# A change to a kernel

A Trainium2 kernel in raw Bass for eight cores. Each change is traced through the code before it is run; then its result is given, and at the end why.

## The inputs

From the reference program:

~~~python
D_MODEL = 1024
BATCH = 8
SEQ = 2048
DEPTH = 4
DEC_BATCH = 128
DEC_SEQ = 4
PAST_LEN = 16384
PAGE_SIZE = 128
N_MIXERS = 2
N_CONV = (DEPTH + 1) // 2
N_POOL = DEPTH // 2
CONV_W = 3
POOL_WINDOWS = (2, 4, 8, 16)
N_POOL_GROUPS = len(POOL_WINDOWS)
POOL_GROUP = D_MODEL // N_POOL_GROUPS
POOL_HIST = max(POOL_WINDOWS) - 1
D_FF = 2816
N_NORMS = 6
EPS = 1e-6
kernel_name = "macaron_conv_pool_hybrid_step"
def setup_inputs(seed: int = 0) -> dict:
    key = jax.random.key(seed)
    ks = jax.random.split(key, 14)
    f32 = jnp.float32
    nrm = lambda k, shape, sc: jax.random.normal(k, shape, f32) * sc
    return {
        "x_prompt": nrm(ks[0], (BATCH, SEQ, D_MODEL), 1.0),
        "x_sample": nrm(ks[1], (DEC_BATCH, DEC_SEQ, D_MODEL), 1.0),
        "state_conv": nrm(ks[2], (N_CONV, DEC_BATCH, CONV_W - 1, D_MODEL), 1.0),
        "state_pool": nrm(ks[3], (N_POOL, DEC_BATCH, POOL_HIST, D_MODEL), 1.0),
        "norm_gains": 1.0 + nrm(ks[4], (DEPTH, N_NORMS, D_MODEL), 0.1),
        "ffn_w_gate": nrm(ks[5], (DEPTH, 2, D_MODEL, D_FF), D_MODEL ** -0.5),
        "ffn_w_up": nrm(ks[6], (DEPTH, 2, D_MODEL, D_FF), D_MODEL ** -0.5),
        "ffn_w_down": nrm(ks[7], (DEPTH, 2, D_FF, D_MODEL), D_FF ** -0.5),
        "conv_w_in": nrm(ks[8], (N_CONV, D_MODEL, 3 * D_MODEL), D_MODEL ** -0.5),
        "conv_kernel": nrm(ks[9], (N_CONV, CONV_W, D_MODEL), CONV_W ** -0.5),
        "conv_w_out": nrm(ks[10], (N_CONV, D_MODEL, D_MODEL), D_MODEL ** -0.5),
        "pool_w_group": nrm(ks[11], (N_POOL, N_POOL_GROUPS, POOL_GROUP, POOL_GROUP), POOL_GROUP ** -0.5),
        "pool_scale": 1.0 + nrm(ks[12], (N_POOL, D_MODEL), 0.1),
    }
~~~

## The kernel

This version passes the check below. Parts that the changes do not touch are left out, as marked.

~~~python
import collections
import numpy as np
import concourse.bass as bass
import concourse.mybir as mybir
from concourse.bass_utils import run_bass_kernel_spmd
F32 = mybir.dt.float32
BF16 = mybir.dt.bfloat16
AF = mybir.ActivationFunctionType
ALU = mybir.AluOpType
D = 1024
DFF = 2816
NCH = 8
NFC = 22
SEQ = 2048
NSQ = 16
NSM = NSQ * 4
NTOK = SEQ + NSM
TS = 424
NT = 5
LAST = NT - 1
NPL = SEQ - LAST * TS
HIST = 15
SW = NSQ * 19
RING = 8
SLOTW = 3072
NXS = 2
NACC = 5
EPS = 1e-6
N_CORES = 8
N_LAYERS = 4
N_SLOTS = 4 * 44 + 2 * 11 + 2 * 1
TW = NCH * TS
TABLE_NS = 1283.0
def mm_ns(w):
    return 2.4 + w / 2.4
def dve_ns(n):
    return 160.0 + n / 0.96
def act_ns(n):
    return 172.0 + n / 1.2
def pool_ns(n):
    return 154.0 + 2.27 * n
class Prog:
    def __init__(self, nc):
        self.nc = nc
        self.eng = {}
        for name in ("pe", "act", "dve", "pool", "sp"):
            self.eng[name] = dict(sem=nc.alloc_semaphore("s_" + name), count=0, waited={}, ops=[])
        self.lastw = {}
        self.readers = {}
        self.dma_cnt = {}
        self.final_tokens = {}
        self.free = {n: 0.0 for n in self.eng}
        self.est_w = collections.defaultdict(float)
        self.est_r = collections.defaultdict(float)
        self.table = "silu"
    def dma_sem(self, name):
        s = self.nc.alloc_semaphore(name)
        self.dma_cnt[s.num] = 0
        return s
    def ready(self, reads, writes):
        t = 0.0
        for r in reads:
            t = max(t, self.est_w[r])
        for w in writes:
            t = max(t, self.est_w[w], self.est_r[w])
        return t
    def op(self, eng, fn, reads=(), writes=(), cost=500.0, dma_sem=None, final=False, table=None):
        e = self.eng[eng]
        deps = {}
        def add(tok):
            if tok is None:
                return
            k = tok[0].num
            if k not in deps or deps[k][1] < tok[1]:
                deps[k] = tok
        for r in reads:
            add(self.lastw.get(r))
        for w in writes:
            add(self.lastw.get(w))
            for tok in self.readers.get(w, {}).values():
                add(tok)
        waits = []
        for k, (sem, val) in deps.items():
            if eng == "pe" and sem is e["sem"]:
                continue
            if e["waited"].get(k, 0) >= val:
                continue
            e["waited"][k] = val
            waits.append((sem, val))
        if dma_sem is not None:
            self.dma_cnt[dma_sem.num] += 16
            tok = (dma_sem, self.dma_cnt[dma_sem.num])
            inc = (dma_sem, 16)
        else:
            e["count"] += 1
            tok = (e["sem"], e["count"])
            inc = (e["sem"], 1)
        e["ops"].append((waits, fn, inc))
        start = max(self.free[eng], self.ready(reads, writes))
        if table is not None and table != self.table:
            self.table = table
            start = max(self.free[eng] + TABLE_NS, start)
        if dma_sem is not None:
            self.free[eng] = start + 60.0
        else:
            self.free[eng] = start + cost
        end = start + cost + 60.0
        for r in reads:
            self.readers.setdefault(r, {})[tok[0].num] = tok
            self.est_r[r] = max(self.est_r[r], end)
        for w in writes:
            self.lastw[w] = tok
            self.readers[w] = {}
            self.est_w[w] = end
            self.est_r[w] = 0.0
        if final:
            self.final_tokens[tok[0].num] = tok
        return tok
    def emit(self):
        nc = self.nc
        finals = list(self.final_tokens.values())
        class FirstWait:
            def __init__(self, h):
                self._h = h
                self._pend = None
            def __getattr__(self, name):
                attr = getattr(self._h, name)
                if not callable(attr):
                    return attr
                def g(*a, **k):
                    ins = attr(*a, **k)
                    if self._pend is not None and hasattr(ins, "_wait_ge"):
                        s_, v_ = self._pend
                        self._pend = None
                        ins._wait_ge(s_, v_)
                    return ins
                return g
        def replay(name, h):
            px = FirstWait(h)
            for waits, fn, inc in self.eng[name]["ops"]:
                for s, v in waits[:-1]:
                    h.wait_ge(s, v)
                px._pend = waits[-1] if waits else None
                ins = fn(px)
                assert px._pend is None
                ins.then_inc(inc[0], inc[1])
        with nc.Block() as block:
            @block.tensor
            def _(h):
                replay("pe", h)
            @block.scalar
            def _(h):
                replay("act", h)
            @block.vector
            def _(h):
                replay("dve", h)
            @block.gpsimd
            def _(h):
                replay("pool", h)
            @block.sync
            def _(h):
                replay("sp", h)
                for s, v in finals:
                    h.wait_ge(s, v)
class Chain:
    def __init__(self):
        self.items = collections.deque()
    def op(self, eng, fn, reads=(), writes=(), **kw):
        self.items.append(("ops", [(eng, fn, list(reads), list(writes), kw)]))
    def group(self, ops):
        self.items.append(("ops", ops))
    def mark(self, m):
        self.items.append(("mark", m))
    def need(self, m):
        self.items.append(("need", m))
    def call(self, fn):
        self.items.append(("call", fn))
class Sched:
    SLACK = {"pe": 0.0, "act": 900.0, "dve": 1100.0, "pool": 1500.0, "sp": 4000.0}
    AHEAD = {"pe": -300.0, "act": 300.0, "dve": 300.0, "pool": 600.0, "sp": 6000.0}
    def __init__(self, P):
        self.P = P
        self.chains = []
        self.done = set()
        self.floor = 0.0
    def now(self):
        return max(self.P.free["pe"], self.floor)
    def step(self, ch, forced):
        P = self.P
        kind, what = ch.items[0]
        if kind == "mark":
            self.done.add(what)
        elif kind == "need":
            if what not in self.done:
                return False
        elif kind == "call":
            what()
        else:
            if not forced:
                eng, fn, reads, writes, kw = what[0]
                now = self.now()
                if P.ready(reads, writes) > now + self.AHEAD[eng]:
                    return False
                if eng != "pe" and P.free[eng] > now + self.SLACK[eng]:
                    return False
            for eng, fn, reads, writes, kw in what:
                P.op(eng, fn, reads, writes, **kw)
        ch.items.popleft()
        return True
    def pump(self):
        for ch in self.chains:
            while ch.items and self.step(ch, False):
                pass
        self.chains = [c for c in self.chains if c.items]
    def force(self):
        for ch in self.chains:
            if not ch.items:
                continue
            kind, what = ch.items[0]
            if kind == "need" and what not in self.done:
                continue
            self.floor = max(self.floor, self.start_of(ch))
            assert self.step(ch, True)
            self.pump()
            return
        assert False, [c.items[0] for c in self.chains if c.items]
    def require(self, marker):
        self.pump()
        while marker not in self.done:
            self.force()
    def flush(self):
        self.pump()
        while self.chains:
            self.force()
def build_program():
    nc = bass.Bass("TRN2", target_bir_lowering=False)
    P = Prog(nc)
    S = Sched(P)
    x_in = nc.dram_tensor("x_in", [NT, 128, TW], F32, kind="ExternalInput").ap()
    sconv = nc.dram_tensor("sconv", [2, 128, NCH * NSQ * 2], F32, kind="ExternalInput").ap()
    spool = nc.dram_tensor("spool", [2, 128, NCH * SW], F32, kind="ExternalInput").ap()
    sold = nc.dram_tensor("sold", [2, NSQ, HIST, D], F32, kind="ExternalInput").ap()
    wstream = nc.dram_tensor("wstream", [N_SLOTS, 128, SLOTW], F32, kind="ExternalInput").ap()
    params_d = nc.dram_tensor("params", [128, 256], F32, kind="ExternalInput").ap()
    y_o = nc.dram_tensor("y_o", [NT, 128, TW], F32, kind="ExternalOutput").ap()
    cs_p = nc.dram_tensor("cs_p", [2, 128, NCH * 2], F32, kind="ExternalOutput").ap()
    cs_s = nc.dram_tensor("cs_s", [2, 128, NCH * NSQ * 2], F32, kind="ExternalOutput").ap()
    ps_p = nc.dram_tensor("ps_p", [2, 128, NCH * HIST], F32, kind="ExternalOutput").ap()
    ps_n = nc.dram_tensor("ps_n", [2, 128, NCH * NSM], F32, kind="ExternalOutput").ap()
    ps_old = nc.dram_tensor("ps_old", [2, NSQ, HIST - 4, D], F32, kind="ExternalOutput").ap()
    xd = nc.dram_tensor("xd", [NT, 128, TW], F32, kind="Internal").ap()
    hT = nc.alloc_sbuf_tensor("hT", [128, NT, NCH, TS], BF16)
    acc = nc.alloc_sbuf_tensor("acc", [128, NACC, TW], F32)
    accb = acc.bitcast(BF16).reshape([128, NACC, 2, NCH, TS])
    acc4 = acc.reshape([128, NACC, NCH, TS])
    xs = nc.alloc_sbuf_tensor("xs", [128, NXS, NCH, TS], F32)
    ring = nc.alloc_sbuf_tensor("ring", [128, RING, SLOTW], BF16)
    gt = nc.alloc_sbuf_tensor("gt", [128, 2, 4, TS], BF16)
    sa = nc.alloc_sbuf_tensor("sa", [128, 2, TS], F32)
    rs = nc.alloc_sbuf_tensor("rs", [128, NXS, TS], F32)
    params = nc.alloc_sbuf_tensor("params_sb", [128, 256], F32)
    ones_bf = nc.alloc_sbuf_tensor("ones_bf", [128, 128], BF16)
    epst = nc.alloc_sbuf_tensor("epst", [128, 2], F32)
    ZW = 2 + NPL + NSQ * 6
    zfw = nc.alloc_sbuf_tensor("zf", [128, 2 * ZW], F32)
    zf = [zfw[:, i * ZW:(i + 1) * ZW] for i in range(2)]
    tb = nc.alloc_sbuf_tensor("tb", [128, 2, TS], F32)
    zc = nc.alloc_sbuf_tensor("zc", [128, NCH, 2], F32)
    chist = nc.alloc_sbuf_tensor("chist", [128, NCH, NSQ * 2], F32)
    poolh = nc.alloc_sbuf_tensor("poolh", [128, NCH, HIST], F32)
    pw = nc.alloc_sbuf_tensor("pw", [128, 2048], BF16)
    samp = nc.alloc_sbuf_tensor("samp", [128, NCH * NSM], F32)
    psamp = samp[:, :].rearrange("p (c k) -> p c k", c=NCH)
    csamp = samp[:, 0:NCH * NSQ * 2].rearrange("p (c k) -> p c k", c=NCH)
    invc = nc.alloc_sbuf_tensor("invc", [128, 4, 16], F32)
    tmpf = nc.alloc_sbuf_tensor("tmpf", [128, 2, 16], F32)
    psa = [nc.alloc_psum_tensor(f"psa{i}", [128, 512], F32) for i in range(4)]
    pso = [nc.alloc_psum_tensor(f"pso{i}", [128, 512], F32) for i in range(3)]
    pss = nc.alloc_psum_tensor("pss", [128, 512], F32)
    ring_sem = [P.dma_sem(f"ring{i}") for i in range(RING)]
    xl_sem = [P.dma_sem(f"xl{i}") for i in range(NXS)]
    xst_sem = [P.dma_sem(f"xst{i}") for i in range(NXS)]
    us_sem = [P.dma_sem(f"us{i}") for i in range(2)]
    misc_sem = P.dma_sem("misc")
    chist_sem = P.dma_sem("chist")
# ... lines 286 to 292 left out
    def next_psa():
        i = cnt["psa"] % 4
        cnt["psa"] += 1
        return i
    def next_pso():
        i = cnt["pso"] % 3
        cnt["pso"] += 1
        return i
    SUBS = []
# ... lines 302 to 305 left out
    HALVES = [tuple(range((NT + 1) // 2)), tuple(range((NT + 1) // 2, NT))]
    LATE = [tuple(range(NT // 2)), tuple(range(NT // 2, NT))]
# ... lines 308 to 312 left out
    for si, (kind, l, s_) in enumerate(SUBS):
# ... lines 314 to 322 left out
    def issue_slots(upto):
        while ws["issued"] < min(upto, len(order)):
            i = ws["issued"]
            s = i % RING
            P.op("pool", lambda g, s=s, i=i: g.dma_start(out=ring[:, s, :], in_=wstream[order[i]]),
                 writes=[("slot", s)], dma_sem=ring_sem[s], cost=9000.0)
            ws["issued"] += 1
    def release(idxs):
        ws["rel"].update(idxs)
        while ws["ptr"] in ws["rel"]:
            ws["rel"].discard(ws["ptr"])
            ws["ptr"] += 1
        issue_slots(ws["ptr"] + RING)
    acc_free = collections.deque(range(NACC))
    acc_n = {"freed": 0, "taken": 0}
    def acc_take():
        if not acc_free:
            S.require(("accfree", acc_n["freed"]))
        return acc_free.popleft()
    def acc_give(a):
        acc_free.append(a)
        S.done.add(("accfree", acc_n["freed"]))
        acc_n["freed"] += 1
    def akeys(a, lo=0, hi=TW):
        return [("acc", a, c) for c in range(lo // TS, (hi - 1) // TS + 1)]
    def hkeys(t, cs=range(NCH)):
        return [("h", c, t) for c in cs]
    def xkeys(s, cs=range(NCH)):
        return [("xs", s, c) for c in cs]
    def gcol(l, n, c):
        return (l * 6 + n) * 8 + c
    def v4(ap):
        return ap.rearrange("p (s k) -> p s k", k=4)
    def npr_of(t):
        return TS if t < LAST else NPL
    def wid(t):
        return TS if t < LAST else NPL + NSM
    P.op("sp", lambda h: h.dma_start(out=params[:], in_=params_d), writes=[("params",)], dma_sem=misc_sem, cost=3000.0)
    P.op("dve", lambda v: v.memset(ones_bf[:], 1.0), writes=[("ones",)], cost=100.0)
    P.op("dve", lambda v: v.memset(epst[:, 0:1], EPS), writes=[("eps",)], cost=100.0)
# ... lines 363 to 369 left out
    amap = {}
    def ch_square(ch, src_fn, skeys_fn, t):
        w = wid(t)
        for half in range(2):
            cs = range(half * 4, half * 4 + 4)
            ch.op("act", lambda a, half=half: a.activation(out=hT[:, t, half * 4:half * 4 + 4, 0:w], in_=src_fn(half), func=AF.Square),
                  reads=skeys_fn(cs), writes=hkeys(t, cs), cost=act_ns(4 * w))
    def ch_stats(ch, t, s, half):
        w = wid(t)
        def f(pe):
            for c in range(NCH):
                mm = pe.matmul(pss[:, 0:w], lhsT=ones_bf[:], rhs=hT[:, t, c, 0:w], start=(c == 0), stop=(c == NCH - 1))
            return mm
        sc = (4.0 if half else 1.0) / D
        ei = 1 if half else 0
        ch.group([
            ("pe", f, hkeys(t) + [("ones",)], [("pss",)], dict(cost=8 * mm_ns(w))),
            ("act", lambda a: a.activation(out=pss[:, 0:w], in_=pss[:, 0:w], func=AF.Ln, scale=sc, bias=epst[:, ei:ei + 1]),
             [("pss",), ("eps",)], [("pss",)], dict(cost=act_ns(w) + 65.0, table="lnexp")),
            ("act", lambda a: a.activation(out=rs[:, s, 0:w], in_=pss[:, 0:w], func=AF.Exp, scale=-0.5),
             [("pss",)], [("rs", s)], dict(cost=act_ns(w), table="lnexp")),
        ])
    def ch_post(ch, l, n, t, s, a_of, half, split):
        w = wid(t)
        ch_square(ch, lambda hf: acc4[:, a_of(), hf * 4:hf * 4 + 4, 0:w], lambda cs: [("accof", t, c) for c in cs], t)
        ch_stats(ch, t, s, half)
        for hf in range(2):
            for c in range(hf * 4, hf * 4 + 4):
                gc_ = gcol(l, n, c)
                ch.op("dve", lambda v, c=c, gc_=gc_: v.scalar_tensor_tensor(
                    out=acc4[:, a_of(), c, 0:w], in0=acc4[:, a_of(), c, 0:w], scalar=params[:, gc_:gc_ + 1], in1=rs[:, s, 0:w],
                    op0=ALU.mult, op1=ALU.mult),
                    reads=[("accof", t, c), ("rs", s), ("params",)], writes=[("accof", t, c)], cost=dve_ns(w) + 40.0)
            cs = range(hf * 4, hf * 4 + 4)
            eng = "dve" if (split and hf == 1) else "pool"
            ch.op(eng, lambda g_, hf=hf: g_.tensor_tensor(
                out=xs[:, s, hf * 4:hf * 4 + 4, 0:w], in0=xs[:, s, hf * 4:hf * 4 + 4, 0:w], in1=acc4[:, a_of(), hf * 4:hf * 4 + 4, 0:w], op=ALU.add),
                reads=xkeys(s, cs) + [("accof", t, c) for c in cs], writes=xkeys(s, cs), cost=dve_ns(4 * w) if eng == "dve" else pool_ns(4 * w))
    def ch_pre(ch, l, n, t, s):
        w = wid(t)
        ch_square(ch, lambda hf: xs[:, s, hf * 4:hf * 4 + 4, 0:w], lambda cs: xkeys(s, cs), t)
        ch_stats(ch, t, s, False)
        for c in range(NCH):
            gc_ = gcol(l, n, c)
            ch.op("dve", lambda v, c=c, gc_=gc_: v.scalar_tensor_tensor(
                out=hT[:, t, c, 0:w], in0=xs[:, s, c, 0:w], scalar=params[:, gc_:gc_ + 1], in1=rs[:, s, 0:w],
                op0=ALU.mult, op1=ALU.mult),
                reads=[("xs", s, c), ("rs", s), ("params",)], writes=[("h", c, t)], cost=dve_ns(w) + 40.0)
    def ch_pool(ch, l, si, t, s, a_of):
        j = l // 2
        npr = npr_of(t)
        W = HIST + npr
        UW = 2 * W
        smp = t == LAST
        U = [0, UW] if not smp else [0, 0]
        A0 = 2 * UW if not smp else UW
        AW = 2 * max(W, SW)
        H = [A0 + AW, A0 + AW + 2 * SW]
        acf = lambda lo, n: acc[:, a_of(), lo:lo + n]
        pair = lambda lo, w_: acf(lo, 2 * w_).rearrange("p (i k) -> p i k", k=w_)
        zfl = lambda n, w_: zfw[:, 0:n].rearrange("p (i k) -> p i k", k=w_)
        aw = lambda lo, hi: [("accof", t, c) for c in range(lo // TS, (hi - 1) // TS + 1)]
        uk = lambda i: ("pu", t, i)
        ak = ("pa", t)
        hk = lambda i: ("phs", t, i)
        zk = [("zf", 0), ("zf", 1)]
        if t > 0:
            ch.need(("winend", si, t - 1))
        else:
            ch.op("dve", lambda v: v.memset(poolh[:], 0.0), writes=[("poolh", g) for g in range(4)], cost=130.0)
        if smp:
            for g in range(2):
                ch.op("sp", lambda h, g=g: h.dma_start(out=acf(H[g], 2 * SW), in_=spool[j, :, g * 2 * SW:(g + 1) * 2 * SW]),
                      writes=[hk(g)] + aw(H[g], H[g] + 2 * SW), dma_sem=us_sem[g], cost=3000.0)
        def windows(src, srck, dst2, tot, w, wn):
            sh = 1
            i = 0
            while sh < w:
                dst, dk = dst2[i % 2]
                lo = 2 * sh - 1
                ch.op("pool", lambda g_, dst=dst, src=src, lo=lo, sh=sh, tot=tot: g_.tensor_tensor(
                    out=dst()[:, :, lo:tot], in0=src()[:, :, lo:tot], in1=src()[:, :, lo - sh:tot - sh], op=ALU.add),
                    reads=srck, writes=dk, cost=pool_ns(2 * tot))
                src, srck = dst, dk
                sh *= 2
                i += 1
            return src, srck
        for g in range(4):
            w = 2 << g
            ui = g % 2
            u = lambda ui=ui: pair(U[ui], W)
            first = aw(U[ui], U[ui] + UW) if g < 2 else []
            uks = [uk(ui if not smp else 0)]
            ch.op("pool", lambda g_, u=u, g=g: g_.tensor_copy(out=u()[:, :, 0:HIST], in_=poolh[:, 2 * g:2 * g + 2, :]),
                  reads=[("poolh", g)], writes=uks + first, cost=260.0)
            for i in range(2):
                c = 2 * g + i
                gc_ = gcol(l, 2, c)
                ch.op("dve", lambda v, u=u, i=i, c=c, gc_=gc_, npr=npr: v.scalar_tensor_tensor(
                    out=u()[:, i, HIST:HIST + npr], in0=xs[:, s, c, 0:npr], scalar=params[:, gc_:gc_ + 1], in1=rs[:, s, 0:npr],
                    op0=ALU.mult, op1=ALU.mult),
                    reads=[("xs", s, c), ("rs", s), ("params",)], writes=uks, cost=dve_ns(npr) + 40.0)
            ch.op("pool", lambda g_, u=u, g=g, npr=npr: g_.tensor_copy(out=poolh[:, 2 * g:2 * g + 2, :], in_=u()[:, :, npr:npr + HIST]),
                  reads=uks, writes=[("poolh", g)], cost=260.0)
            firsta = aw(A0, A0 + AW) if g == 0 else []
            A = lambda: pair(A0, W)
            B = lambda: zfl(UW, W)
            if g == 0:
                ch.op("pool", lambda g_, A=A, u=u, W=W: g_.tensor_tensor(out=A()[:, :, 1:W], in0=u()[:, :, 1:W], in1=u()[:, :, 0:W - 1], op=ALU.add),
                      reads=uks, writes=[ak] + firsta, cost=pool_ns(2 * W))
                win, wk = A, [ak]
            else:
                win, wk = windows(u, uks, [(A, [ak]), (B, zk)], W, w, 2)
            ch.op("dve", lambda v, win=win, u=u, g=g, w=w, npr=npr: v.scalar_tensor_tensor(
                out=hT[:, t, 2 * g:2 * g + 2, 0:npr], in0=win()[:, :, HIST:HIST + npr], scalar=1.0 / w, in1=u()[:, :, HIST:HIST + npr],
                op0=ALU.mult, op1=ALU.subtract),
                reads=wk + uks, writes=hkeys(t, (2 * g, 2 * g + 1)), cost=dve_ns(2 * npr))
            if t == 0:
                for i in range(2):
                    ch.op("dve", lambda v, win=win, g=g, i=i: v.tensor_tensor(out=tmpf[:, i, 0:HIST], in0=win()[:, i, HIST:2 * HIST], in1=invc[:, g, 0:HIST], op=ALU.mult),
                          reads=wk + [("invc", g)], writes=[("tmpf", i)], cost=120.0)
                    ch.op("dve", lambda v, u=u, g=g, i=i: v.tensor_tensor(out=hT[:, t, 2 * g + i, 0:HIST], in0=tmpf[:, i, 0:HIST], in1=u()[:, i, HIST:2 * HIST], op=ALU.subtract),
                          reads=[("tmpf", i)] + uks, writes=[("h", 2 * g + i, t)], cost=120.0)
            if smp:
                hb = g % 2
                us = lambda hb=hb: pair(H[hb], SW)
                usk = [hk(hb)]
                us4 = lambda hb=hb, i=0: acf(H[hb] + i * SW, SW).rearrange("p (s k) -> p s k", k=19)
                for i in range(2):
                    c = 2 * g + i
                    gc_ = gcol(l, 2, c)
                    ch.op("dve", lambda v, us4=us4, i=i, c=c, gc_=gc_: v.scalar_tensor_tensor(
                        out=us4(i=i)[:, :, HIST:19], in0=v4(xs[:, s, c, NPL:NPL + NSM]), scalar=params[:, gc_:gc_ + 1], in1=v4(rs[:, s, NPL:NPL + NSM]),
                        op0=ALU.mult, op1=ALU.mult),
                        reads=[("xs", s, c), ("rs", s), ("params",)] + usk, writes=usk, cost=250.0)
                    ch.op("act", lambda a, us4=us4, i=i, c=c: a.activation(out=v4(psamp[:, c, :]), in_=us4(i=i)[:, :, HIST:19], func=AF.Copy),
                          reads=usk, writes=[("samp",)], cost=260.0)
                As = lambda: pair(A0, SW)
                Bs = lambda: zfl(2 * SW, SW)
                wins, wsk = windows(us, usk, [(As, [ak]), (Bs, zk)], SW, w, 2)
                for i in range(2):
                    c = 2 * g + i
                    ch.op("dve", lambda v, wins=wins, us4=us4, i=i, c=c, w=w: v.scalar_tensor_tensor(
                        out=v4(hT[:, t, c, NPL:NPL + NSM]), in0=wins()[:, i, :].rearrange("p (s k) -> p s k", k=19)[:, :, HIST:19], scalar=1.0 / w,
                        in1=us4(i=i)[:, :, HIST:19], op0=ALU.mult, op1=ALU.subtract),
                        reads=wsk + usk, writes=[("h", c, t)], cost=250.0)
                if g + 2 < 4:
                    g2 = g + 2
                    ch.op("sp", lambda h, g2=g2, hb=hb: h.dma_start(out=acf(H[hb], 2 * SW), in_=spool[j, :, g2 * 2 * SW:(g2 + 1) * 2 * SW]),
                          writes=usk, dma_sem=us_sem[hb], cost=3000.0)
        ch.mark(("winend", si, t))
        wsk_all = [uk(0), uk(1), ak, hk(0), hk(1)]
        for dc in range(NCH):
            g, dsub = dc // 2, dc % 2
            box = {}
            def fp(pe, g=g, dsub=dsub, box=box):
                for cc in range(2):
                    o_ = (g * 2 + cc) * 256 + dsub * 128
                    mm = pe.matmul(pso[box["io"]][:, 0:wid(t)], lhsT=pw[:, o_:o_ + 128], rhs=hT[:, t, 2 * g + cc, 0:wid(t)],
                                   start=(cc == 0), stop=(cc == 1))
                return mm
            sc = 240 + j * 8 + dc
            ch.items.append(("pool_out", (box, fp, g, dc, sc, t, a_of, wsk_all)))
        if smp:
            ch.op("sp", lambda h: h.dma_start(out=ps_n[j], in_=samp[:, :]),
                  reads=[("samp",)], dma_sem=psn_sem, final=True, cost=3000.0)
            ch.op("sp", lambda h: h.dma_start(out=ps_p[j], in_=poolh[:].rearrange("p c k -> p (c k)")),
                  reads=[("poolh", g) for g in range(4)], dma_sem=psp_sem, final=True, cost=3000.0)
    def resolve(keys):
        out = []
        for k in keys:
            out.append(("acc", amap[k[1]], k[2]) if k[0] == "accof" else k)
        return out
    def start_of(ch):
        kind, what = ch.items[0]
        if kind != "ops":
            return 0.0
        eng, fn, reads, writes, kw = what[0]
        return max(P.ready(resolve(reads), resolve(writes)), P.free[eng]) - S.AHEAD[eng]
    S.start_of = start_of
    step0 = S.step
    def step(ch, forced):
        kind, what = ch.items[0]
        if kind == "pool_out":
            box, fp, g, dc, sc, t, a_of, wsk_all = what
            io = cnt["pso"] % 3
            reads = hkeys(t, (2 * g, 2 * g + 1)) + [("pw",)]
            if not forced:
                if P.ready(reads, [("pso", io)]) > S.now() - 300.0 or P.free["act"] > S.now() + 900.0:
                    return False
            box["io"] = next_pso()
            P.op("pe", fp, reads=reads, writes=[("pso", io)], cost=2 * mm_ns(wid(t)))
            a = a_of()
            P.op("act", lambda e, io=io, dc=dc, sc=sc, a=a: e.activation(out=acc4[:, a, dc, 0:wid(t)], in_=pso[io][:, 0:wid(t)], func=AF.Copy, scale=params[:, sc:sc + 1]),
                 reads=[("pso", io), ("params",)], writes=[("acc", a, dc)] + wsk_all, cost=act_ns(wid(t)) + 30.0)
            ch.items.popleft()
            return True
        if kind == "ops":
            ch.items[0] = ("ops", [(e_, f_, resolve(r_), resolve(w_), k_) for e_, f_, r_, w_, k_ in what])
            ok = step0(ch, forced)
            if not ok:
                ch.items[0] = ("ops", what)
            return ok
        return step0(ch, forced)
    S.step = step
    def make_chain(si, t):
        kind, l, s_ = SUBS[si] if si >= 0 else (None, 0, 0)
        ch = Chain()
        w = wid(t)
        k = cnt["chain"]
        cnt["chain"] += 1
        s = k % NXS
        if k >= NXS:
            ch.need(("chain", k - NXS))
        src = x_in if si <= 0 else xd
        ch.op("sp", lambda h: h.dma_start(out=xs[:, s, :, :], in_=src[t].rearrange("p (c k) -> p c k", c=NCH)),
              reads=[("xd", t)] if si > 0 else [], writes=xkeys(s), dma_sem=xl_sem[s], cost=8000.0)
        hold = {}
        def a_of():
            return hold["a"]
        def take():
            hold["a"] = amap[t]
        if si >= 0:
            ch.need(("fin", si, t))
            ch.call(take)
            nxt = SUBS[si + 1] if si + 1 < len(SUBS) else None
            to_pool = nxt is not None and nxt[0] == "pool"
            n = 3 if kind == "conv" else (1 if s_ == 0 else 5)
            ch_post(ch, l, n, t, s, a_of, kind == "ffn", not to_pool)
            if to_pool:
                ch_square(ch, lambda hf: xs[:, s, hf * 4:hf * 4 + 4, 0:w], lambda cs: xkeys(s, cs), t)
                ch_stats(ch, t, s, False)
                ch_pool(ch, l, si + 1, t, s, a_of)
                ch_post(ch, l, 3, t, s, a_of, False, False)
                si += 1
                nxt = SUBS[si + 1]
            def give():
                acc_give(amap[t])
                del amap[t]
            ch.call(give)
            dst = xd if nxt is not None else y_o
            ch.op("sp", lambda h: h.dma_start(out=dst[t].rearrange("p (c k) -> p c k", c=NCH), in_=xs[:, s, :, :]),
                  reads=xkeys(s), writes=[("xd", t)], dma_sem=xst_sem[s], final=nxt is None, cost=8000.0)
        else:
            nxt = SUBS[0]
        if nxt is not None:
            nk, nl, ns = nxt
            ch_pre(ch, nl, 2 if nk == "conv" else (0 if ns == 0 else 4), t, s)
            ch.mark(("h", si + 1, t))
        ch.mark(("chain", k))
        S.chains.append(ch)
    outs = collections.deque()
    def run_outs(n):
        for _ in range(min(n, len(outs))):
            outs.popleft()()
            S.pump()
    def slot_ready(idx):
        while ws["issued"] <= idx:
            assert outs, ("slot not loaded", idx, ws)
            run_outs(1)
    def ffn(si, groups):
        kind, l, s_ = SUBS[si]
# ... lines 632 to 643 left out
        for ui, (b0, gi, t, closes) in enumerate(units):
            u = ui % 2
            G = groups[gi]
# ... lines 647 to 649 left out
            for jj in range(G):
# ... lines 651 to 655 left out
                ia, ib = next_psa(), next_psa()
                def fa(pe, s, i, off, t=t, w=w):
                    for k in range(NCH):
                        mm = pe.matmul(psa[i][:, 0:w], lhsT=ring[:, s, off + k * 128:off + (k + 1) * 128],
                                       rhs=hT[:, t, k, 0:w], start=(k == 0), stop=(k == NCH - 1))
                    return mm
# ... lines 662 to 671 left out
            for c in range(NCH):
                def out(c=c, gi=gi, t=t, u=u, G=G, slots=slots, b0=b0, closes=closes, w=w):
# ... lines 674 to 676 left out
                    io = next_pso()
                    def fo(pe):
                        for jj in range(G):
                            mm = pe.matmul(pso[io][:, 0:w], lhsT=ring[:, slots[jj], 2048 + c * 128:2048 + (c + 1) * 128],
                                           rhs=gt[:, u, jj, 0:w], start=(jj == 0), stop=(jj == G - 1))
                        return mm
# ... lines 683 to 694 left out
                outs.append(out)
    def conv(si):
        kind, l, s_ = SUBS[si]
        j = l // 2
# ... lines 699 to 701 left out
        P.op("sp", lambda h: h.dma_start(out=chist[:].rearrange("p c k -> p (c k)"), in_=sconv[j]), writes=[("chist",)], dma_sem=chist_sem, cost=3000.0)
        P.op("dve", lambda v: v.memset(zc[:], 0.0), writes=[("zc", c) for c in range(NCH)], cost=100.0)
        zn = 0
        for hi, ts in enumerate(HALVES):
            b0 = base[si] + hi * 11
            bslot = {}
            def b2(c, t):
                return accb[:, bslot[t], (t - ts[0]) % 2, c, 0:wid(t)]
            def b2key(c, t):
                return ("acc", bslot[t], ((t - ts[0]) % 2) * 4 + c // 2)
# ... lines 712 to 724 left out
                P.op("sp", lambda h: h.dma_start(out=cs_s[j], in_=samp[:, 0:NCH * NSQ * 2]), reads=[("samp",)], dma_sem=css_sem, final=True, cost=3000.0)
                P.op("sp", lambda h: h.dma_start(out=cs_p[j], in_=zc[:].rearrange("p c k -> p (c k)")), reads=[("zc", c) for c in range(NCH)], dma_sem=csp_sem, final=True, cost=3000.0)
            slot_ready(b0 + 10)
            wslots = [(b0 + 8 + i) % RING for i in range(3)]
            for t in ts:
# ... lines 730 to 732 left out
                for dc in range(NCH):
                    io = next_pso()
                    def fw(pe, dc=dc, io=io, w=w, bs=[b2(cc, t) for cc in range(NCH)], wslots=wslots):
                        for cc in range(NCH):
                            mm = pe.matmul(pso[io][:, 0:w], lhsT=ring[:, wslots[cc // 3], (cc % 3) * 1024 + dc * 128:(cc % 3) * 1024 + (dc + 1) * 128],
                                           rhs=bs[cc], start=(cc == 0), stop=(cc == NCH - 1))
                        return mm
# ... lines 740 to 749 left out
    def conv_step(j, c, t, s, zi, bb, bk, kcol):
        w = wid(t)
        npr = npr_of(t)
# ... lines 753 to 757 left out
        zk = ("zf", zi)
# ... lines 759 to 765 left out
        for bank, bkey, off in ((psa[ic], ("psa", ic), 1024), (psa[iv], ("psa", iv), 2048), (pso[io], ("pso", io), 0)):
            def fm(pe, bank=bank, off=off):
                for k in range(NCH):
                    mm = pe.matmul(bank[:, 0:w], lhsT=ring[:, s, off + k * 128:off + (k + 1) * 128], rhs=hT[:, t, k, 0:w],
                                   start=(k == 0), stop=(k == NCH - 1))
                return mm
# ... lines 772 to 809 left out
        P.op("sp", lambda h, j=j: h.dma_start(out=ps_old[j], in_=sold[j, :, 4:HIST, :]), dma_sem=h2h_sem, final=True, cost=3000.0)
    for si, (kind, l, s_) in enumerate(SUBS):
# ... lines 812 to 819 left out
def _kblock(w):
    return w.reshape(8, 128, w.shape[1]).transpose(1, 0, 2).reshape(128, 8 * w.shape[1])
# ... lines 822 to 848 left out
def build_params(norm_gains, conv_kernel, pool_scale):
    pr = np.zeros((128, 256), np.float32)
    pr[:, 0:192] = norm_gains.reshape(24, 8, 128).transpose(2, 0, 1).reshape(128, 192)
    pr[:, 192:240] = conv_kernel.reshape(6, 8, 128).transpose(2, 0, 1).reshape(128, 48)
    pr[:, 240:256] = pool_scale.reshape(2, 8, 128).transpose(2, 0, 1).reshape(128, 16)
    return pr
_NC_CACHE = {}
def kernel(x_prompt, x_sample, state_conv, state_pool, norm_gains, ffn_w_gate, ffn_w_up, ffn_w_down,
# ... lines 857 to 869 left out
        sp = np.zeros((2, 128, NCH, NSQ, 19), np.float32)
# ... lines 871 to 878 left out
    R = res.results
# ... lines 880 to 898 left out
~~~

## The check

Each version is built for the chip and then run in the instruction-level simulator with its race detector on. The run must end, and the outputs must be finite and agree with the reference within bounds. A version can fail by a data race, a semaphore race, a deadlock, NaN or inf, wrong values, a read of memory that it has not written, or a refusal by the build. The simulator fills memory that was never written with NaN and refuses most reads of bytes that still belong to an earlier tile.

## Change 1, to the kernel above

~~~diff
--- before.py
+++ after.py
@@ -23,14 +23,15 @@
 SW = NSQ * 19
 RING = 8
 SLOTW = 3072
-NXS = 2
-NACC = 5
+NBIG = 7
+NRS = 3
 EPS = 1e-6
 N_CORES = 8
 N_LAYERS = 4
 N_SLOTS = 4 * 44 + 2 * 11 + 2 * 1
 TW = NCH * TS
 TABLE_NS = 1283.0
+LOAD_NS = 11000.0
 def mm_ns(w):
     return 2.4 + w / 2.4
 def dve_ns(n):
@@ -175,14 +176,17 @@
         self.items.append(("need", m))
     def call(self, fn):
         self.items.append(("call", fn))
+    def take(self, box):
+        self.items.append(("take", box))
 class Sched:
-    SLACK = {"pe": 0.0, "act": 900.0, "dve": 1100.0, "pool": 1500.0, "sp": 4000.0}
+    SLACK = {"pe": 0.0, "act": 1200.0, "dve": 2200.0, "pool": 3000.0, "sp": 4000.0}
     AHEAD = {"pe": -300.0, "act": 300.0, "dve": 300.0, "pool": 600.0, "sp": 6000.0}
     def __init__(self, P):
         self.P = P
         self.chains = []
         self.done = set()
         self.floor = 0.0
+        self.free_slots = None
     def now(self):
         return max(self.P.free["pe"], self.floor)
     def step(self, ch, forced):
@@ -217,7 +221,7 @@
             if not ch.items:
                 continue
             kind, what = ch.items[0]
-            if kind == "need" and what not in self.done:
+            if (kind == "need" and what not in self.done) or (kind == "take" and not self.free_slots):
                 continue
             self.floor = max(self.floor, self.start_of(ch))
             assert self.step(ch, True)
@@ -250,14 +254,13 @@
     ps_old = nc.dram_tensor("ps_old", [2, NSQ, HIST - 4, D], F32, kind="ExternalOutput").ap()
     xd = nc.dram_tensor("xd", [NT, 128, TW], F32, kind="Internal").ap()
     hT = nc.alloc_sbuf_tensor("hT", [128, NT, NCH, TS], BF16)
-    acc = nc.alloc_sbuf_tensor("acc", [128, NACC, TW], F32)
-    accb = acc.bitcast(BF16).reshape([128, NACC, 2, NCH, TS])
-    acc4 = acc.reshape([128, NACC, NCH, TS])
-    xs = nc.alloc_sbuf_tensor("xs", [128, NXS, NCH, TS], F32)
+    acc = nc.alloc_sbuf_tensor("acc", [128, NBIG, TW], F32)
+    accb = acc.bitcast(BF16).reshape([128, NBIG, 2, NCH, TS])
+    acc4 = acc.reshape([128, NBIG, NCH, TS])
     ring = nc.alloc_sbuf_tensor("ring", [128, RING, SLOTW], BF16)
     gt = nc.alloc_sbuf_tensor("gt", [128, 2, 4, TS], BF16)
     sa = nc.alloc_sbuf_tensor("sa", [128, 2, TS], F32)
-    rs = nc.alloc_sbuf_tensor("rs", [128, NXS, TS], F32)
+    rs = nc.alloc_sbuf_tensor("rs", [128, NRS, TS], F32)
     params = nc.alloc_sbuf_tensor("params_sb", [128, 256], F32)
     ones_bf = nc.alloc_sbuf_tensor("ones_bf", [128, 128], BF16)
     epst = nc.alloc_sbuf_tensor("epst", [128, 2], F32)
@@ -278,8 +281,8 @@
     pso = [nc.alloc_psum_tensor(f"pso{i}", [128, 512], F32) for i in range(3)]
     pss = nc.alloc_psum_tensor("pss", [128, 512], F32)
     ring_sem = [P.dma_sem(f"ring{i}") for i in range(RING)]
-    xl_sem = [P.dma_sem(f"xl{i}") for i in range(NXS)]
-    xst_sem = [P.dma_sem(f"xst{i}") for i in range(NXS)]
+    xl_sem = [P.dma_sem(f"xl{i}") for i in range(NBIG)]
+    xst_sem = [P.dma_sem(f"xst{i}") for i in range(NBIG)]
     us_sem = [P.dma_sem(f"us{i}") for i in range(2)]
     misc_sem = P.dma_sem("misc")
     chist_sem = P.dma_sem("chist")
@@ -333,8 +336,9 @@
             ws["rel"].discard(ws["ptr"])
             ws["ptr"] += 1
         issue_slots(ws["ptr"] + RING)
-    acc_free = collections.deque(range(NACC))
-    acc_n = {"freed": 0, "taken": 0}
+    acc_free = collections.deque(range(NBIG))
+    S.free_slots = acc_free
+    acc_n = {"freed": 0}
     def acc_take():
         if not acc_free:
             S.require(("accfree", acc_n["freed"]))
@@ -347,8 +351,8 @@
         return [("acc", a, c) for c in range(lo // TS, (hi - 1) // TS + 1)]
     def hkeys(t, cs=range(NCH)):
         return [("h", c, t) for c in cs]
-    def xkeys(s, cs=range(NCH)):
-        return [("xs", s, c) for c in cs]
+    def okeys(box, cs=range(NCH)):
+        return [("of", box, c) for c in cs]
     def gcol(l, n, c):
         return (l * 6 + n) * 8 + c
     def v4(ap):
@@ -389,46 +393,60 @@
             ("act", lambda a: a.activation(out=rs[:, s, 0:w], in_=pss[:, 0:w], func=AF.Exp, scale=-0.5),
              [("pss",)], [("rs", s)], dict(cost=act_ns(w), table="lnexp")),
         ])
-    def ch_post(ch, l, n, t, s, a_of, half, split):
+    def ch_post(ch, l, n, t, s, A, X, half, keep=False):
         w = wid(t)
-        ch_square(ch, lambda hf: acc4[:, a_of(), hf * 4:hf * 4 + 4, 0:w], lambda cs: [("accof", t, c) for c in cs], t)
+        ch_square(ch, lambda hf: acc4[:, A["a"], hf * 4:hf * 4 + 4, 0:w], lambda cs: okeys(A, cs), t)
         ch_stats(ch, t, s, half)
         for hf in range(2):
             for c in range(hf * 4, hf * 4 + 4):
                 gc_ = gcol(l, n, c)
                 ch.op("dve", lambda v, c=c, gc_=gc_: v.scalar_tensor_tensor(
-                    out=acc4[:, a_of(), c, 0:w], in0=acc4[:, a_of(), c, 0:w], scalar=params[:, gc_:gc_ + 1], in1=rs[:, s, 0:w],
+                    out=acc4[:, A["a"], c, 0:w], in0=acc4[:, A["a"], c, 0:w], scalar=params[:, gc_:gc_ + 1], in1=rs[:, s, 0:w],
                     op0=ALU.mult, op1=ALU.mult),
-                    reads=[("accof", t, c), ("rs", s), ("params",)], writes=[("accof", t, c)], cost=dve_ns(w) + 40.0)
+                    reads=[("of", A, c), ("rs", s), ("params",)], writes=[("of", A, c)], cost=dve_ns(w) + 40.0)
             cs = range(hf * 4, hf * 4 + 4)
-            eng = "dve" if (split and hf == 1) else "pool"
+            eng = "dve" if hf == 1 else "pool"
             ch.op(eng, lambda g_, hf=hf: g_.tensor_tensor(
-                out=xs[:, s, hf * 4:hf * 4 + 4, 0:w], in0=xs[:, s, hf * 4:hf * 4 + 4, 0:w], in1=acc4[:, a_of(), hf * 4:hf * 4 + 4, 0:w], op=ALU.add),
-                reads=xkeys(s, cs) + [("accof", t, c) for c in cs], writes=xkeys(s, cs), cost=dve_ns(4 * w) if eng == "dve" else pool_ns(4 * w))
-    def ch_pre(ch, l, n, t, s):
+                out=acc4[:, X["a"], hf * 4:hf * 4 + 4, 0:w], in0=acc4[:, X["a"], hf * 4:hf * 4 + 4, 0:w],
+                in1=acc4[:, A["a"], hf * 4:hf * 4 + 4, 0:w], op=ALU.add),
+                reads=okeys(X, cs) + okeys(A, cs), writes=okeys(X, cs), cost=dve_ns(4 * w) if eng == "dve" else pool_ns(4 * w))
+        if not keep:
+            ch.call(lambda: acc_give(A["a"]))
+    def ch_load(ch, t, src):
+        X = {}
+        ch.take(X)
+        ch.op("sp", lambda h: h.dma_start(out=acc4[:, X["a"], :, :], in_=src[t].rearrange("p (c k) -> p c k", c=NCH)),
+              reads=[("xd", t)] if src is xd else [], writes=okeys(X), dma_sem=lambda: xl_sem[X["a"]], cost=LOAD_NS)
+        return X
+    def ch_store(ch, t, X, dst):
+        ch.op("sp", lambda h: h.dma_start(out=dst[t].rearrange("p (c k) -> p c k", c=NCH), in_=acc4[:, X["a"], :, :]),
+              reads=okeys(X), writes=[("xd", t)], dma_sem=lambda: xst_sem[X["a"]], final=dst is y_o, cost=10000.0)
+    def ch_pre(ch, l, n, t, s, X):
         w = wid(t)
-        ch_square(ch, lambda hf: xs[:, s, hf * 4:hf * 4 + 4, 0:w], lambda cs: xkeys(s, cs), t)
+        ch_square(ch, lambda hf: acc4[:, X["a"], hf * 4:hf * 4 + 4, 0:w], lambda cs: okeys(X, cs), t)
         ch_stats(ch, t, s, False)
         for c in range(NCH):
             gc_ = gcol(l, n, c)
             ch.op("dve", lambda v, c=c, gc_=gc_: v.scalar_tensor_tensor(
-                out=hT[:, t, c, 0:w], in0=xs[:, s, c, 0:w], scalar=params[:, gc_:gc_ + 1], in1=rs[:, s, 0:w],
+                out=hT[:, t, c, 0:w], in0=acc4[:, X["a"], c, 0:w], scalar=params[:, gc_:gc_ + 1], in1=rs[:, s, 0:w],
                 op0=ALU.mult, op1=ALU.mult),
-                reads=[("xs", s, c), ("rs", s), ("params",)], writes=[("h", c, t)], cost=dve_ns(w) + 40.0)
-    def ch_pool(ch, l, si, t, s, a_of):
+                reads=[("of", X, c), ("rs", s), ("params",)], writes=[("h", c, t)], cost=dve_ns(w) + 40.0)
+        ch.call(lambda: acc_give(X["a"]))
+    def ch_pool(ch, l, si, t, s, A, X):
         j = l // 2
         npr = npr_of(t)
         W = HIST + npr
         UW = 2 * W
         smp = t == LAST
         U = [0, UW] if not smp else [0, 0]
+        a_of = lambda: A["a"]
         A0 = 2 * UW if not smp else UW
         AW = 2 * max(W, SW)
         H = [A0 + AW, A0 + AW + 2 * SW]
         acf = lambda lo, n: acc[:, a_of(), lo:lo + n]
         pair = lambda lo, w_: acf(lo, 2 * w_).rearrange("p (i k) -> p i k", k=w_)
         zfl = lambda n, w_: zfw[:, 0:n].rearrange("p (i k) -> p i k", k=w_)
-        aw = lambda lo, hi: [("accof", t, c) for c in range(lo // TS, (hi - 1) // TS + 1)]
+        aw = lambda lo, hi: [("of", A, c) for c in range(lo // TS, (hi - 1) // TS + 1)]
         uk = lambda i: ("pu", t, i)
         ak = ("pa", t)
         hk = lambda i: ("phs", t, i)
@@ -466,20 +484,20 @@
                 c = 2 * g + i
                 gc_ = gcol(l, 2, c)
                 ch.op("dve", lambda v, u=u, i=i, c=c, gc_=gc_, npr=npr: v.scalar_tensor_tensor(
-                    out=u()[:, i, HIST:HIST + npr], in0=xs[:, s, c, 0:npr], scalar=params[:, gc_:gc_ + 1], in1=rs[:, s, 0:npr],
+                    out=u()[:, i, HIST:HIST + npr], in0=acc4[:, X["a"], c, 0:npr], scalar=params[:, gc_:gc_ + 1], in1=rs[:, s, 0:npr],
                     op0=ALU.mult, op1=ALU.mult),
-                    reads=[("xs", s, c), ("rs", s), ("params",)], writes=uks, cost=dve_ns(npr) + 40.0)
+                    reads=[("of", X, c), ("rs", s), ("params",)], writes=uks, cost=dve_ns(npr) + 40.0)
             ch.op("pool", lambda g_, u=u, g=g, npr=npr: g_.tensor_copy(out=poolh[:, 2 * g:2 * g + 2, :], in_=u()[:, :, npr:npr + HIST]),
                   reads=uks, writes=[("poolh", g)], cost=260.0)
             firsta = aw(A0, A0 + AW) if g == 0 else []
-            A = lambda: pair(A0, W)
-            B = lambda: zfl(UW, W)
+            WA = lambda: pair(A0, W)
+            WB = lambda: zfl(UW, W)
             if g == 0:
-                ch.op("pool", lambda g_, A=A, u=u, W=W: g_.tensor_tensor(out=A()[:, :, 1:W], in0=u()[:, :, 1:W], in1=u()[:, :, 0:W - 1], op=ALU.add),
+                ch.op("pool", lambda g_, WA=WA, u=u, W=W: g_.tensor_tensor(out=WA()[:, :, 1:W], in0=u()[:, :, 1:W], in1=u()[:, :, 0:W - 1], op=ALU.add),
                       reads=uks, writes=[ak] + firsta, cost=pool_ns(2 * W))
-                win, wk = A, [ak]
+                win, wk = WA, [ak]
             else:
-                win, wk = windows(u, uks, [(A, [ak]), (B, zk)], W, w, 2)
+                win, wk = windows(u, uks, [(WA, [ak]), (WB, zk)], W, w, 2)
             ch.op("dve", lambda v, win=win, u=u, g=g, w=w, npr=npr: v.scalar_tensor_tensor(
                 out=hT[:, t, 2 * g:2 * g + 2, 0:npr], in0=win()[:, :, HIST:HIST + npr], scalar=1.0 / w, in1=u()[:, :, HIST:HIST + npr],
                 op0=ALU.mult, op1=ALU.subtract),
@@ -499,9 +517,9 @@
                     c = 2 * g + i
                     gc_ = gcol(l, 2, c)
                     ch.op("dve", lambda v, us4=us4, i=i, c=c, gc_=gc_: v.scalar_tensor_tensor(
-                        out=us4(i=i)[:, :, HIST:19], in0=v4(xs[:, s, c, NPL:NPL + NSM]), scalar=params[:, gc_:gc_ + 1], in1=v4(rs[:, s, NPL:NPL + NSM]),
+                        out=us4(i=i)[:, :, HIST:19], in0=v4(acc4[:, X["a"], c, NPL:NPL + NSM]), scalar=params[:, gc_:gc_ + 1], in1=v4(rs[:, s, NPL:NPL + NSM]),
                         op0=ALU.mult, op1=ALU.mult),
-                        reads=[("xs", s, c), ("rs", s), ("params",)] + usk, writes=usk, cost=250.0)
+                        reads=[("of", X, c), ("rs", s), ("params",)] + usk, writes=usk, cost=250.0)
                     ch.op("act", lambda a, us4=us4, i=i, c=c: a.activation(out=v4(psamp[:, c, :]), in_=us4(i=i)[:, :, HIST:19], func=AF.Copy),
                           reads=usk, writes=[("samp",)], cost=260.0)
                 As = lambda: pair(A0, SW)
@@ -517,6 +535,8 @@
                     g2 = g + 2
                     ch.op("sp", lambda h, g2=g2, hb=hb: h.dma_start(out=acf(H[hb], 2 * SW), in_=spool[j, :, g2 * 2 * SW:(g2 + 1) * 2 * SW]),
                           writes=usk, dma_sem=us_sem[hb], cost=3000.0)
+            if g == 3:
+                ch.call(lambda: acc_give(X["a"]))
         ch.mark(("winend", si, t))
         wsk_all = [uk(0), uk(1), ak, hk(0), hk(1)]
         for dc in range(NCH):
@@ -538,8 +558,11 @@
     def resolve(keys):
         out = []
         for k in keys:
-            out.append(("acc", amap[k[1]], k[2]) if k[0] == "accof" else k)
+            out.append(("acc", k[1]["a"], k[2]) if k[0] == "of" else k)
         return out
+    def lazy(kw):
+        d = kw.get("dma_sem")
+        return dict(kw, dma_sem=d()) if callable(d) else kw
     def start_of(ch):
         kind, what = ch.items[0]
         if kind != "ops":
@@ -550,6 +573,12 @@
     step0 = S.step
     def step(ch, forced):
         kind, what = ch.items[0]
+        if kind == "take":
+            if not acc_free:
+                return False
+            what["a"] = acc_free.popleft()
+            ch.items.popleft()
+            return True
         if kind == "pool_out":
             box, fp, g, dc, sc, t, a_of, wsk_all = what
             io = cnt["pso"] % 3
@@ -565,7 +594,7 @@
             ch.items.popleft()
             return True
         if kind == "ops":
-            ch.items[0] = ("ops", [(e_, f_, resolve(r_), resolve(w_), k_) for e_, f_, r_, w_, k_ in what])
+            ch.items[0] = ("ops", [(e_, f_, resolve(r_), resolve(w_), lazy(k_)) for e_, f_, r_, w_, k_ in what])
             ok = step0(ch, forced)
             if not ok:
                 ch.items[0] = ("ops", what)
@@ -575,47 +604,42 @@
     def make_chain(si, t):
         kind, l, s_ = SUBS[si] if si >= 0 else (None, 0, 0)
         ch = Chain()
-        w = wid(t)
         k = cnt["chain"]
         cnt["chain"] += 1
-        s = k % NXS
-        if k >= NXS:
-            ch.need(("chain", k - NXS))
-        src = x_in if si <= 0 else xd
-        ch.op("sp", lambda h: h.dma_start(out=xs[:, s, :, :], in_=src[t].rearrange("p (c k) -> p c k", c=NCH)),
-              reads=[("xd", t)] if si > 0 else [], writes=xkeys(s), dma_sem=xl_sem[s], cost=8000.0)
-        hold = {}
-        def a_of():
-            return hold["a"]
-        def take():
-            hold["a"] = amap[t]
-        if si >= 0:
+        s = k % NRS
+        if k >= NRS:
+            ch.need(("chain", k - NRS))
+        if si < 0:
+            X = ch_load(ch, t, x_in)
+            nxt = SUBS[0]
+        else:
+            A = {}
             ch.need(("fin", si, t))
-            ch.call(take)
+            ch.call(lambda: A.update(a=amap.pop(t)))
+            if k >= 2:
+                ch.need(("x", k - 2))
+            X = ch_load(ch, t, xd if si else x_in)
             nxt = SUBS[si + 1] if si + 1 < len(SUBS) else None
-            to_pool = nxt is not None and nxt[0] == "pool"
             n = 3 if kind == "conv" else (1 if s_ == 0 else 5)
-            ch_post(ch, l, n, t, s, a_of, kind == "ffn", not to_pool)
-            if to_pool:
-                ch_square(ch, lambda hf: xs[:, s, hf * 4:hf * 4 + 4, 0:w], lambda cs: xkeys(s, cs), t)
+            if nxt is not None and nxt[0] == "pool":
+                ch_post(ch, l, n, t, s, A, X, True, keep=True)
+                ch_store(ch, t, X, xd)
+                ch_square(ch, lambda hf: acc4[:, X["a"], hf * 4:hf * 4 + 4, 0:wid(t)], lambda cs: okeys(X, cs), t)
                 ch_stats(ch, t, s, False)
-                ch_pool(ch, l, si + 1, t, s, a_of)
-                ch_post(ch, l, 3, t, s, a_of, False, False)
+                ch_pool(ch, l, si + 1, t, s, A, X)
+                ch.mark(("x", k))
+                X = ch_load(ch, t, xd)
+                ch_post(ch, l, 3, t, s, A, X, False)
                 si += 1
                 nxt = SUBS[si + 1]
-            def give():
-                acc_give(amap[t])
-                del amap[t]
-            ch.call(give)
-            dst = xd if nxt is not None else y_o
-            ch.op("sp", lambda h: h.dma_start(out=dst[t].rearrange("p (c k) -> p c k", c=NCH), in_=xs[:, s, :, :]),
-                  reads=xkeys(s), writes=[("xd", t)], dma_sem=xst_sem[s], final=nxt is None, cost=8000.0)
-        else:
-            nxt = SUBS[0]
+            else:
+                ch_post(ch, l, n, t, s, A, X, kind == "ffn")
+            ch_store(ch, t, X, xd if nxt is not None else y_o)
         if nxt is not None:
             nk, nl, ns = nxt
-            ch_pre(ch, nl, 2 if nk == "conv" else (0 if ns == 0 else 4), t, s)
+            ch_pre(ch, nl, 2 if nk == "conv" else (0 if ns == 0 else 4), t, s, X)
             ch.mark(("h", si + 1, t))
+        ch.mark(("x", k))
         ch.mark(("chain", k))
         S.chains.append(ch)
     outs = collections.deque()
~~~

### Trace

1. The diff in order.
   - Constants: NXS=2 and NACC=5 become NBIG=7 and NRS=3; LOAD_NS is new.
   - Chain gets `take`; SLACK grows; `force` skips a `take` while no slot is free.
   - `xs` goes; `acc`, `accb` and `acc4` have 7 slots; `rs` has 3 rows.
   - xl_sem and xst_sem have 7 semaphores each.
   - `acc_free` holds 7 slots; `xkeys` becomes `okeys(box)`.
   - ch_post uses boxes A and X; its second-half add is always on DVE; it frees A unless `keep`.
   - ch_load and ch_store are new; ch_pre frees X.
   - ch_pool reads X, frees it after g=3, and renames A/B to WA/WB.
   - resolve, lazy and step handle boxes, late semaphores and `take`.
   - make_chain is rebuilt; the pool branch stores X to xd, drops it, and loads a second X.

2. Space. TW = 8*424 = 3392, so a slot is 13568 bytes. Seven slots are 94976, exactly the old 5 acc + 2 xs. rs grows by 1696. Bytes per partition: hT 33920, acc 94976, ring 49152, gt 6784, sa 3392, rs 5088, params 1024, ones 256, epst 8, zf 3600, tb 3392, zc 64, chist 1024, poolh 480, pw 4096, samp 2048, invc 256, tmpf 128. The sum is 209688. The Trainium skill's SBUF page gives about 208 KiB usable; about 3,100 bytes remain, more than padding of these few tensors needs. The printed allocations fit.

3. Semaphores. Can two loads on xl_sem[a] be in flight at once? A later load into slot a writes all eight ("acc",a,c) keys, so it waits on the slot's last writer and readers, and the users of the first load waited for its 16. For xst_sem[a], a store is a reader of the slot, so the next writer waits for it. One semaphore per slot, with ordered reuse, closes this. `dma_sem=lambda: xl_sem[X["a"]]` is called by `lazy` when the op reaches the head, after its `take`.

4. Unhashable keys. `("of", box, c)` contains a dict. `start_of` and `step` resolve before `P.ready` or `P.op` sees it, and `resolve` yields ("acc", slot, c). The group in ch_stats uses only h, pss and rs keys. No raw box reaches a dictionary.

5. Slot deadlock. Each chain waits for ("x", k-2) before its first load. A pool chain frees X after g=3 and marks ("x",k) before the second `take`. With five accumulators and two X, all seven are used, and the X freed at g=3 supplies the second load. `force` passes over a starved `take`. No cycle appears in the printed lines; the ffn and conv takes are partly left out.

6. Pool scratch in A. For t<4, W=439, U=[0,878], A0=1756, end 2634 < 3392. For t=4, W=367, A0=734, H=[1468,2076], end 2684. The `aw` keys name slot A through the box, and pool_out writes `wsk_all`, so it waits on all scratch readers. Intact. `zfw` holds 900 floats and needs 878.

7. Freeing X at g=3. The last readers of X are the DVE gain multiplies, issued before the `call`. They are recorded as readers of ("acc",X,c), and the pending xd store is too. The second load reads ("xd",t), so it waits for that store. The DRAM round trip is ordered.

8. When do the closures read the boxes? `P.op` stores `fn`; it runs only in `replay`, at `ins = fn(px)`, after all scheduling. A closure therefore sees whatever its variables hold at the end. In ch_post, ch_pre, ch_store and ch_pool, X is a parameter and never rebound there, so each keeps its own dict. In ch_load the local X is likewise private.

9. The pool branch of make_chain is different:
   `ch_square(ch, lambda hf: acc4[:, X["a"], hf * 4:hf * 4 + 4, 0:wid(t)], lambda cs: okeys(X, cs), t)`
   Here X is make_chain's own local. Some lines later stands `X = ch_load(ch, t, xd)`, which rebinds that same variable. Does ch_square freeze it? It calls `skeys_fn(cs)` at once, so the dependency keys name the first box X1. But `in_=src_fn(half)` sits inside the instruction lambda and runs at emit, when X is the second box X2. The instruction is ordered for slot X1 and reads slot X2["a"].

10. Can the two slots be equal? The deque is FIFO: `acc_free.append` on give, `popleft` on take. Equality requires the deque to be empty when X1 is returned at g=3. For tile 0 that is possible: five accumulators plus X1(0) and X1(1) fill seven slots, so X2(0) gets X1(0) back. For later tiles, tile t-1 has returned A(t-1) at the end of its second ch_post and X2(t-1) at the end of ch_pre; those, when earlier in the deque, are handed out before X1(t). So X2(1) can be A(0), and similarly for a middle tile 2 and last tile 4. Two pool sublayers give ten chances, and a different slot is expected in most of them.

11. What does the stray read meet? Take X2(1)=A(0). Tile 1's Square may be issued while tile 0 works in A(0): Pool `tensor_tensor` windows write A0 there, DVE writes U, and DVE scales it in ch_post. The Square's recorded waits are for X1(1)'s adds and hT. Later writers of slot X2 do not see this Square among `readers`, because it was recorded under X1's keys. Past DVE and Pool writes may be covered by the waits on X1's adds, but writes after the Square, DMA writes into the other slot included, have no such wait. The later DMA load into X2 likewise waits only on that slot's recorded users. Engines are independent and ordered only by semaphores, as the Trainium skill's architecture page states, so some of these pairs are unordered unless a chain of other waits happens to cover them.

12. Even where the accesses happen to be ordered, the mean square comes from foreign bytes: the rs for the pool norm is wrong, and so are pool output and state. Those slots have been written before, so NaN from untouched memory is unlikely.

13. Remaining places. The `lambda: A.update(a=amap.pop(t))` closure uses an A never rebound. The DVE add has in-SBUF operands all starting at partition 0, so it is legal. `s = k % NRS` is guarded by ("chain", k-3).

14. Weighing. The certain defect is the late-bound X in the pool-branch Square: keys for one slot, bytes of another. The detector should meet an unordered read against a write of that slot during the run, before outputs are compared; wrong values are the second possibility. The forecast is a data race on the seven-slot buffer.

Verdict before the run: it fails with a data race (chance of passing: 4 in 100).

### Result

The version failed with a data race.

~~~text
RaceCondition: Single-core race (core 0)
WRITE(acc) without proper synchronization with prior op READ(acc) which is Activation instruction #744, but this WRITE is only synchronized with Activation instructions through #743. The current op is SDMA packets on HWDGE queue of SP (qSPDynamicHW) engines 0,1,2,3,4,5,6,7,8,9,10,11,12,13,14,15 (#49 on engine 0).
Prior Instruction I-26519 : ACT Activation wait:S[s_pool]>=145 out=[dt.bfloat16@hT_set+6784:[[16960, 128], [1, 1696]]] in=[dt.float32@acc_set+10176:[[23744, 128], [1, 1696]], 0, 1, 0] func=ActivationFunctionType.Square  update:S[s_act]++1
Current Instruction I-36189 :  SP DMACopy wait:S[s_act]>=732 out=[dt.float32@acc_set+10176:[[23744, 128], [1, 3392]]] in=[dt.float32@xd_set+434176:[[3392, 128], [1, 3392]]] queue=qSPDynamicHW mode=Copy oob_is_err=True cce_op=AluOpType.bypass single_packet=False ant_dge_precooked=True  update:S[xl3]+=16
~~~

## Trying a fix

Step 9 found it. ACT Square #744 writes hT_set+6784 (tile 2) and reads acc_set+10176, 3*3392, slot 3: the rebound second X. Its keys name the first box, so the load of xd_set+434176 (tile 1) into slot 3 waits only for s_act>=732.

~~~diff
--- before.py
+++ after.py
@@ -625,5 +625,5 @@
                 ch_post(ch, l, n, t, s, A, X, True, keep=True)
                 ch_store(ch, t, X, xd)
-                ch_square(ch, lambda hf: acc4[:, X["a"], hf * 4:hf * 4 + 4, 0:wid(t)], lambda cs: okeys(X, cs), t)
+                ch_square(ch, lambda hf, X=X: acc4[:, X["a"], hf * 4:hf * 4 + 4, 0:wid(t)], lambda cs, X=X: okeys(X, cs), t)
                 ch_stats(ch, t, s, False)
                 ch_pool(ch, l, si + 1, t, s, A, X)
~~~

The default argument fixes the first box when the chain is made, so the Square reads the slot its keys name. Recorded waits, issue order, semaphore counts and the 209688-byte total stay the same, so the scheduling that already completed is unchanged. The other printed closures use boxes that are never rebound. The remaining risk is a fault after #744, in the reuse of pool scratch or in left-out lines; none shows in the printed code. Chance of passing: 91 in 100.

The patched version passed the check.

The run confirms that binding X when the chain is built clears the race; it was not run on a chip. The patch cures the fault and gives up nothing. The `X=X` in the keys lambda changes nothing, since those keys were already computed at once. "waits only for s_act>=732": that is the wait attached to the DMA; `replay` issues a list's other waits before it, through `waits[:-1]`.

## Why change 1 failed

The deciding rule is Python's: a closure reads its variable when it is called, while a default argument is read when the lambda is made. Before the change the Square read `xs[:, s, ...]`, and `s` was never rebound. On a chip (not run) the Square would still be unordered against the DMA, as the skill pages let engines meet only through semaphores, and its mean square would come from another slot.

The trace in hindsight. Step 9 decided it, resting on step 8. The message settles the doubt of step 11 for one pair: the Square against a DMA load into the same slot. Which of tile 1's loads it is, the message does not say; its reload is likely.

Step 4, "The group in ch_stats uses only h, pss and rs keys": it also uses `("ones",)` and `("eps",)`; neither holds a box, so the step's conclusion stands.

Step 5, "Each chain waits for ("x", k-2) before its first load": chains with `si < 0` call `ch_load` with no such need, and the others have it only for `k >= 2`.

Step 10, "Equality requires the deque to be empty when X1 is returned": other takes between the return and the second `take` can pop the slots ahead of it, so an occupied deque also allows equality.

Step 11, "waits only on that slot's recorded users": a load from `xd` also reads `("xd", t)` and so waits for that tile's last store; this does not order it after the Square.

The slot histories in step 10, and the claim of no cycle in step 5, rested on left-out takes in ffn and conv. The failing version stopped at the race, so the wrong values of step 12 were never compared; the patched version passed.

To carry over. When a change rebinds a local such as `X` after handing lambdas over it to deferred code, check when each lambda runs, separating the one evaluated for dependency keys from the one evaluated at emission.
